# A change to a kernel

A Trainium2 kernel in raw Bass. Each change is traced through the code before it is run; then its result is given, and at the end why.

## The inputs

From the reference program:

~~~python
D_MODEL = 1024
BATCH = 1
SEQ = 1024
DEPTH = 1
N_META = 16
GRID_W = 64
HEAD_DIM = 64
N_Q_HEADS = 8
N_KV_HEADS = 2
GQA_GROUP = N_Q_HEADS // N_KV_HEADS
ATTN_WIDTH = N_Q_HEADS * HEAD_DIM
KV_WIDTH = N_KV_HEADS * HEAD_DIM
FOURIER_GROUPS = 8
FOURIER_GROUP_DIM = 64
FOURIER_WIDTH = FOURIER_GROUPS * FOURIER_GROUP_DIM
MIX_WIDTH = FOURIER_WIDTH + ATTN_WIDTH
IN_WIDTH = 2 * FOURIER_WIDTH + ATTN_WIDTH + 2 * KV_WIDTH + ATTN_WIDTH
SPLIT_POINTS = (FOURIER_WIDTH, 2 * FOURIER_WIDTH, 2 * FOURIER_WIDTH + ATTN_WIDTH,
                2 * FOURIER_WIDTH + ATTN_WIDTH + KV_WIDTH,
                2 * FOURIER_WIDTH + ATTN_WIDTH + 2 * KV_WIDTH)
Q_BLOCK = 128
ROPE_THETA = 10000.0
AXIS_ROT_DIM = HEAD_DIM // 2
AXIS_N_FREQ = AXIS_ROT_DIM // 2
EPS = 1e-6
ATT_HEADS = 8
ATT_WIDTH = ATT_HEADS * HEAD_DIM
CONV_GROUPS = 8
CONV_WIDTH = D_MODEL - ATT_WIDTH
CONV_K = 3
FFN_CONV_K = 3
D_FF = 2816
RMS_EPS = 1e-6
_drawn_inputs = setup_inputs
def setup_inputs(seed=0):
    out = dict(first_inputs(seed))
    for name, value in second_inputs(seed + 1).items():
        if name != "x":
            out[name + "_2"] = value
    return out
def setup_inputs(seed=0):
    import zlib
    import numpy as np
    out = dict(_drawn_inputs(seed))
    spreads = {}
    factors = {'b_fmix': 4.271, 'q_norm_g': 8.0, 'k_norm_g': 8.0}
    for name, (base, spread) in spreads.items():
        noise = np.random.default_rng([zlib.crc32(name.encode()), seed]).standard_normal(out[name].shape)
        drawn = base * np.exp(spread * noise) if base else spread * noise
        out[name] = __import__('jax').numpy.asarray(drawn.astype(out[name].dtype))
    for name, factor in factors.items():
        out[name] = (out[name] * factor).astype(out[name].dtype)
    return out
~~~

## The kernel

This version passes the check below. Parts that the changes do not touch are left out, as marked.

~~~python
from contextlib import ExitStack
import concourse.bass as bass
import numpy as np
from concourse import mybir
F32 = mybir.dt.float32
F32R = mybir.dt.float32r
ALU = mybir.AluOpType
ACT = mybir.ActivationFunctionType
AX = mybir.AxisListType.X
P = 128
D = 1024
KT = D // P
N_TOK = 1024
TT = N_TOK // P
# ... lines 15 to 17 left out
DH = 64
HEADS = 8
KV_HEADS = 2
GROUP = HEADS // KV_HEADS
FW = 512
# ... lines 23 to 31 left out
KTILES = 9
FF = 2816
FT = FF // P
PAIR = 2 * P
PAIRS = HEADS * TT // 2
NEG = -2.0 ** 100
# ... lines 38 to 44 stand in the diff
CONVS = [[(kind, f) for kind in ("cc", "cx", "cb")] for f in range(4)]
BESIDE = (CONVS[0][1:] + GATES[0:3] + CONVS[1][:1] + CONVS[1][1:] + GATES[3:6] + CONVS[2][:1]
          + CONVS[2][1:] + GATES[6:10] + CONVS[3][:1] + CONVS[3][1:] + GATES[10:])
SEGMENTS = (6, 6, 7, 8)
UNIT = 2 * KT * 3
HALF_UNIT = UNIT // 2
COVER = 20
AHEAD = 3 * UNIT + COVER
# ... lines 53 to 61 stand in the diff
C_MIX = C_V2 + 4
C_BR = C_MIX + 9 + len(BESIDE)
C_OUT2 = C_BR + KT
C_UP = C_OUT2 + 8
# ... lines 66 to 71 left out
T_DFT = T_FIN + 2 * NF
T_KV = T_DFT + 32
T_Q = T_KV + KTILES
T_OUT = T_Q + TT
T_V2 = T_OUT + 2 * TT
T_OUT2 = T_V2 + TT
U_FGATE = 0
U_AGATE = 4
U_UP = 8
N_U = 0
N_A1 = N_U + KTILES
# ... lines 83 to 163 left out
def two_block_kernel(nc, a, const, scratch, out):
    ctx = ExitStack()
    with ctx:
        S = {name: ctx.enter_context(nc.semaphore(name)) for name in SEMS}
        TM = tm_signals()
        base = (nc.sbuf_base + 63) // 64 * 64
        def at(name, shape, first, dt=F32):
            size = int(np.prod(shape[1:]))
            assert first + size <= TOP, (name, first + size, TOP)
            return nc.alloc_sbuf_tensor_at(name, shape, dt, offset=base + 4 * first)
# ... lines 174 to 177 left out
        IDENT = at("ident", [P, P], c0)
        VEC = at("vectors", [P, 3, VROWS], c0 + 128)
        SS = at("sumsq", [P, 16], c0 + 288)
# ... lines 181 to 185 left out
        RSTD = at("rstd", [P, 16], c0 + 384)
# ... lines 187 to 195 left out
        R2 = A0 + 17408
# ... lines 197 to 209 left out
        FC = at("f_in", [P, 2, 2, NF, FW], R2, F32R)
        DE = at("dft", [P, 2, 2, 4, HALF], R1, F32R)
        TAILR = at("dft_tail_raw", [P, 4, HALF], R2 + 10240)
        TAIL = at("dft_tail", [P, 2, 4, HALF], R2 + 11280, F32R)
        CWRAW = at("channel_raw", [P, 2, P], R2 + 19456)
        WBD = at("w_fmix_blocks", [P, 4, P], R2 + 19712)
        CW = at("channel_w", [P, 2, 2, 4, P], R2 + 20224, F32R)
        ROPER = at("rope_raw", [P, 2, KTILES, DH], R2 + 16416)
# ... lines 218 to 237 stand in the diff
        OT = at("attended", [P, 4, PAIR], T0 + 3624)
        PT = at("probs_t", [P, 2, KTILES, 4 * P], R1, F32R)
        MIXA = at("mixed_a", [P, 2, 4, N_TOK], R1 + 9216, F32R)
        MFR = at("mixed_f_raw", [P, 4, N_TOK], R2)
        MIXF = at("mixed_f", [P, 2, 4, N_TOK], R1, F32R)
        H = at("h", [P, TT, D], R2)
# ... lines 244 to 263 left out
        CTC = (at("conv_hi", [P, 4, N_TOK], B + 4096, F32R), at("conv_lo", [P, 4, N_TOK], B, F32R))
        ATR = at("att_raw", [P, 4, N_TOK], B + 17408)
        ATC = (at("att_hi", [P, 4, N_TOK], B + 8192, F32R), at("att_lo", [P, 4, N_TOK], B + 17408, F32R))
# ... lines 267 to 273 left out
        SIDE = at("w_side", [P, 2, 2, SLOT], R2 + 17408, F32R)
        UB = at("up_buf", [P, 2, N_TOK], c1)
        A4 = at("ffn_in", [P, 2, KT, N_TOK], R1, F32R)
        FFT = at("ffn_mid", [P, FT, N_TOK], TOP - FT * N_TOK)
        FS = at("ffn_split", [P, 2, 2, N_TOK], R1, F32R)[:, :, :, 0:FW]
# ... lines 279 to 282 left out
        PB = ctx.enter_context(nc.psum_tensor("psum", [P, 8, 512], F32))
        def pair(d):
            return PB[:, 2 * d:2 * d + 2, :].rearrange("p b n -> p (b n)")
# ... lines 286 to 292 stand in the diff
            return r.bitcast(F32)
        def tokens_of(u):
            return (META + P * u, P) if u < TT else (0, META)
        def pair_place(p):
            r = DH * (p // 4 % 2)
            return slice(r, r + DH), slice(PAIR * (p % 4), PAIR * (p % 4) + PAIR), p % 4
        def turned(i):
            return sum(stick_tile(x) // 4 + 1 for x in range(i))
        def down_ready(eng, half, t):
            if t < 3:
                eng.wait_ge(S["dn_mm"], 3 * half + t + 1)
            else:
                eng.wait_ge(S["w_used"], C_DOWN + FT * (half + 1))
# ... lines 306 to 316 left out
        def mix_ready(eng, u, h):
            if h:
                eng.wait_ge(S["w_used"], C_MIX + u + 1)
# ... lines 320 to 329 left out
        scratch = dict(scratch)
        for name, shape in (("gates", (2, D, N_TOK)), ("att", (512, N_TOK)), ("conv", (512, N_TOK))):
            scratch[name] = nc.dram_tensor(f"scratch_{name}", shape, F32, kind="Internal").ap()
# ... lines 333 to 351 left out
        def _(sp):
# ... lines 353 to 357 left out
            for n, c in enumerate(ORDER):
                if c == 2:
                    small_loads(sp)
                if c == C_BR:
# ... lines 362 to 365 left out
                    for f in range(3):
                        sp.dma_start(ATR[:, f, :], scratch["att"][P * f:P * f + P, :]).then_inc(S["as_in"], 16)
                if c == C_BR + 1:
                    sp.wait_ge(S["z_mm"], STEPS)
                    sp.wait_ge(S["cv_st"], 64)
                    for f in range(4):
                        sp.dma_start(CTR[:, f, :], scratch["conv"][P * f:P * f + P, :]).then_inc(S["ct_in"], 16)
                if n >= 2:
                    sp.wait_ge(S["w_split"], n - 1)
# ... lines 375 to 379 left out
                for first, src in parts:
# ... lines 381 to 384 left out
                    sp.dma_start(dst, src).then_inc(S[f"w_staged{n % 2}"], 16)
            with sp.Fori(1, FT) as j:
                for s in range(2):
                    sp.wait_ge(S["w_split"], j * 2 + (C_UP + s - 1))
# ... lines 389 to 391 left out
            for half in range(2):
                with sp.Fori(0, FT // 2) as j:
                    for s in range(2):
                        sp.wait_ge(S["w_split"], j * 2 + (C_DOWN + FT * half + s - 1))
# ... lines 396 to 398 left out
        def _(pool):
            def split(c, s, hi, lo, width, staged, free):
                pool.wait_ge(S[f"w_staged{s}"], staged)
                if free is not None:
                    pool.wait_ge(S["w_used"], free)
                w = width - 8
                pool.tensor_tensor(hi[:, w:width], WS[:, s, w:width], ZERO[:, :], ALU.add)
                pool.tensor_scalar(hi[:, 0:w], WS[:, s, 0:w], 1.0, 0.0, ALU.mult, ALU.add).then_inc(S["w_hi"], 1)
                pool.wait_ge(S["w_hi"], c + 1)
                pool.tensor_tensor(lo[:, 0:width], WS[:, s, 0:width], plain(hi[:, 0:width]),
# ... lines 409 to 415 stand in the diff
                split(c, c % 2, *slot(c), w_dram[c][0], staged[c % 2], c - 3 if c >= 4 else None)
            def run(c_from, c_to, parts):
                whole = (c_to - c_from) // 4 * 4
# ... lines 419 to 442 left out
        def _(pe):
            n_nt, n_tm, n_fm = 0, 0, 0
            def settle(nt=0, tm=0, fm=0):
                for name, count in (("nt_free", nt), ("tm_free", tm), ("fm_free", fm)):
                    if count:
                        pe.wait_ge(S[name], count)
            def three(dst, sh, sl, mh, ml, first, last):
                pe.matmul(dst, sh, mh, start=first, stop=False)
                pe.matmul(dst, sh, ml, start=False, stop=False)
                return pe.matmul(dst, sl, mh, start=False, stop=last)
            def transpose_tile(n, n0, first_use, rows=P):
                pe.wait_ge(S["nt_xn"], n + 1)
                if n - first_use >= 2:
                    pe.wait_ge(S["nt_free"], n - 1)
                for k in range(KT):
                    ins = pe.transpose(pair_tiles(n % 2)[:, k, 0:rows], XN[first_use][0:rows, n % 2, P * k:P * k + P],
                                       IDENT[0:rows, 0:rows])
                ins.then_inc(S["nt_mm"], 1)
            def tm_units(t0, units, c0, chunks, ncols, stat, before=None, after=None, follows=False, lead=1):
                def part(u, j):
                    n, ins = t0 + u, None
                    if j == 0:
                        if before is not None:
                            before(u)
                        if u >= 4 or follows:
                            pe.wait_ge(S["tm_free"], n - 3)
                    if u == 0:
                        pe.wait_ge(S["w_split"], turn_of(c0 + j) + 1)
                    mh, ml = slot(c0 + j)
                    for q in range(WCH // ncols):
                        k = j * (WCH // ncols) + q
                        sh, sl = stat(u, k)
                        ins = three(PB[0:sh.shape[1], tm_bank(n), 0:ncols], sh, sl, mh[:, q * ncols:(q + 1) * ncols],
                                    ml[:, q * ncols:(q + 1) * ncols], k == 0, k == KT - 1)
                    if u == units - 1:
                        ins.then_inc(S["w_used"], 1)
                    elif j == chunks - 1:
                        ins.then_inc(S["tm_mm"], 1)
                for j in range(chunks):
                    for u in range(lead):
                        part(u, j)
                if after is not None:
                    for u in range(lead):
                        after(u)
                for u in range(lead, units - 2):
                    for j in range(chunks):
                        part(u, j)
                    if after is not None:
                        after(u)
                for j in range(chunks):
                    part(units - 2, j)
                    part(units - 1, j)
# ... lines 495 to 512 stand in the diff
            pe.wait_ge(S["vec_in"], 48)
            for i in range(3):
                ins = pe.transpose(PB[:, 7, VROWS * i:VROWS * (i + 1)], VROW[:, i, :], IDENT[0:VROWS, 0:VROWS])
            ins.then_inc(S["vec_t"], 1)
            settle(nt=KTILES)
# ... lines 518 to 523 left out
            def fold_stat(u, k):
                h, first, rows = folded(u)
                if u % NF == 0:
                    pe.wait_ge(S["fold_done"], KT * h + k + 1)
# ... lines 528 to 530 left out
            pe.wait_ge(S["tm_free"], 2 * NF)
            for h in range(2):
                for kind in range(2):
                    c = C_DFT + 2 * h + kind
                    pe.wait_ge(S["w_split"], c + 1)
                    mh, ml = slot(c)
                    for ct in range(4):
                        n = T_DFT + 16 * h + 4 * kind + ct
                        pe.wait_ge(S["tm_free"], n - 3)
                        for i in range(NF):
                            sh, sl = (FC[:, x, kind, i, P * ct:P * ct + P] for x in range(2))
# ... lines 542 to 544 left out
                        ins.then_inc(S["w_used"] if ct == 3 else S["tm_mm"], 1)
                pe.wait_ge(S["tm_free"], T_DFT + 16 * h + 8)
                pe.wait_ge(S["cw_done"], 2)
                for j in range(4):
                    for kind in range(2):
                        n = T_DFT + 16 * h + 8 + 2 * j + kind
# ... lines 551 to 597 stand in the diff
                    if i:
                        pe.wait_ge(S["sc_exp"], 3 * i - 2 + b)
# ... lines 600 to 613 left out
            def attend(p, part):
# ... lines 615 to 619 left out
                dst = PB[:, 6 + p % 2, 0:PAIR]
                for kt in (range(5), range(5, KTILES))[part]:
                    ph, pl = (PT[:, x, kt, PAIR * (p % 2):PAIR * (p % 2) + PAIR] for x in range(2))
                    pe.matmul(dst, VV[:, kt, g, 0:P], ph, start=kt == 0, stop=False)
                    pe.matmul(dst[0:DH, :], VV[:, kt, g, P:P + DH], ph, start=False, stop=False)
                    ins = pe.matmul(dst, VV[:, kt, g, 0:P], pl, start=False, stop=kt == KTILES - 1)
# ... lines 626 to 638 stand in the diff
            def mix_stat(u, k):
                if u == 0 and k < 4:
                    pe.wait_ge(S["mf_done"], k + 1)
                elif u == 0 and k == 4:
# ... lines 643 to 646 left out
            tm_units(T_OUT + TT, TT, C_OUT + 4, 4, FW, mix_stat, follows=True, lead=2,
                     after=lambda u: transpose_tile(N_A2 + u - LAG, N_A2, N_A2) if u >= LAG else None)
# ... lines 649 to 652 left out
            tm_units(T_V2, TT, C_V2, 4, FW, a2_stat, follows=True,
                     before=lambda u: pe.wait_ge(S["nt_free"], N_A2 + u + 1),
                     after=lambda u: transpose_tile(N_A2 + TT - LAG + u, N_A2, N_A2) if u < LAG else None)
            settle(tm=T_OUT2)
            at_unit, at_matmul = 0, 0
            def mix(count):
                nonlocal at_unit, at_matmul
                for _ in range(count):
                    h, m = divmod(at_matmul, UNIT // 2)
                    k, x = divmod(m, 3)
                    if at_matmul == 0:
                        pe.wait_ge(S["w_split"], C_MIX + at_unit + 1)
# ... lines 665 to 667 left out
                    sh, sl = slot(C_MIX + at_unit)
                    mh, ml = a2_half(k, h)
                    ins = pe.matmul(mix_bank(h), (sl if x == 2 else sh)[:, P * k:P * k + P], ml if x == 1 else mh,
                                    start=m == 0, stop=m == UNIT // 2 - 1)
                    if m == UNIT // 2 - 1:
                        ins.then_inc(S["w_used" if h else "mix_half"], 1)
# ... lines 674 to 737 left out
            def branch(f, br):
                m, ready, first = ((CTC, "ct_done", 4), (ATC, "as_done", 0))[br]
# ... lines 740 to 753 left out
                sh, sl = slot(C_BR + f)
# ... lines 755 to 773 left out
            tm_units(T_OUT2 + TT, TT, C_OUT2 + 4, 4, FW, mr_stat, follows=True, lead=2,
                     after=lambda u: transpose_tile(N_A4 + u - LAG, N_A4, N_A4) if u >= LAG else None)
            def up_half(s, h, beside=False):
                for k in range(KT):
                    sh, sl = (SIDE[:, s, 0, :], SIDE[:, s, 1, :]) if beside else slot(C_UP + s)
# ... lines 779 to 805 left out
            for half in range(2):
                def down(j, s, first=False, last=False):
# ... lines 808 to 811 left out
                    for t in ((2, 3, 0, 1) if first and not half else range(4)):
# ... lines 813 to 817 left out
                        sh, sl = (FS[:, s % 2, x, P * t:P * t + P] for x in range(2))
# ... lines 819 to 832 left out
        def _(act):
# ... lines 834 to 839 left out
            def link(ins):
                act.wait_ge(S["a_chain"], mark(ins))
            def load_tables():
                act.add_instruction(mybir.InstLoadActFuncSet(
                    name=nc.get_next_instruction_name(), act_func_set_id=EXP_AND_LN,
                    engine=mybir.EngineType.Activation, ins=[], outs=[]))
# ... lines 846 to 858 left out
            def ready(n):
                name, value = TM[n]
                act.wait_ge(S[name], value)
# ... lines 862 to 890 left out
            for j in range(2 * KT):
# ... lines 892 to 894 left out
                act.activation(AF[:, 0, k, FOLDS * h:FOLDS * h + n], FSUM[:, j % 2, 0:n], ACT.Copy).then_inc(S["fold_hi"], 1)
            act.wait_ge(S["cw_mm"], 1)
            for i in range(2):
                act.activation(CW[:, 0, i, :, :], PB[:, i, :].rearrange("p (j n) -> p j n", j=4),
                               ACT.Copy).then_inc(S["cw_hi"], 1)
            act.wait_ge(S["tail_in"], 16)
            act.activation(TAIL[:, 0, :, :], TAILR[:, :, :], ACT.Copy).then_inc(S["tail_hi"], 1)
            act.wait_ge(S["fpad"], 1)
            for u in range(2 * NF):
                h, _, rows = folded(u)
                ready(T_FIN + u)
                act.activation(FC[0:rows, 0, h, u % NF, :], PB[0:rows, tm_bank(T_FIN + u), :],
                               ACT.Copy).then_inc(S["tm_hi"], 1)
            for h in range(2):
                for m in range(8):
# ... lines 910 to 913 left out
                    act.activation(DE[:, 0, m // 4, m % 4, :], PB[:, tm_bank(n), 0:HALF], ACT.Copy).then_inc(S["tm_hi"], 1)
                if h:
                    act.wait_ge(S["w_used"], C_DFT + 4)
                    load_tile(N_A1, 0, x_tile(0))
                    load_tile(N_A1, 1, x_tile(1))
                for j in range(4):
                    n = T_DFT + 16 * h + 8 + 2 * j
                    ready(n)
                    if j >= 2 or h:
# ... lines 923 to 928 stand in the diff
                first, rows = tokens_of(t)
                if t + 2 < KTILES:
                    load_tile(N_A1, t + 2, x_tile(t + 2), n + 1)
# ... lines 932 to 959 stand in the diff
                    first, rows = tokens_of(u - 1)
# ... lines 961 to 967 stand in the diff
                    ready(n)
                    act.activation(SQ[:, (KTILES + u) % 2, :], PB[:, tm_bank(n), :], ACT.Square).then_inc(S["pr_sq"], 1)
                    guess(P, 8 * ((KTILES + u) % 2), HEADS, 1.0 / DH, True)
                if u:
# ... lines 972 to 988 stand in the diff
                act.dma_start(AG[r:r + DH, b % 2, :], scratch["a_gate"][DH * h:DH * h + DH, FW * c:FW * c + FW])\
                   .then_inc(S[f"ag_in{b % 2}"], 16)
            def probs_hi(i, groups=range(3)):
# ... lines 992 to 994 left out
                for g in groups:
# ... lines 996 to 999 left out
                    act.activation(PT[0:rows, 0, kts, P * t:P * t + P],
                                   PB[0:rows, 3 + g, 0:P * (4 if g < 2 else 1)].rearrange("p (k n) -> p k n", n=P),
                                   ACT.Copy).then_inc(S["pt_hi"], 1)
            def row_sum_inv(p):
# ... lines 1004 to 1007 left out
                link(act.activation(rc, PB[DH:P, 6 + p % 2, 0:PAIR], ACT.Ln))
                act.activation(rc, rc, ACT.Exp, scale=-1.0).then_inc(S["o_inv"], 1)
            def attended_hi(p):
                row, col, buf = pair_place(p)
                act.wait_ge(S["o_out"], p + 1)
# ... lines 1013 to 1023 stand in the diff
                if i:
                    probs_hi(i - 1, range(2))
# ... lines 1026 to 1035 left out
                if i == HEADS * TT // 2 + 2:
                    act.dma_start(MFR[:, :, :], scratch["mixed_f"].rearrange("(k p) n -> p k n", p=P)).then_inc(S["mf_in"], 16)
# ... lines 1038 to 1043 left out
            for f in range(4):
                if f >= 2:
                    attended_hi(PAIRS - 4 + f)
                act.activation(MIXF[:, 0, f, :], MFR[:, f, :], ACT.Copy).then_inc(S["mf_hi"], 1)
# ... lines 1048 to 1054 left out
            for m in range(2, TT + 2):
                act.wait_ge(S["tm_free"], T_OUT + m - 1)
                load_residual(m)
            def hi_of_tile(n, dst, t):
                act.wait_ge(S["nt_mm"], n + 1)
                act.activation(dst[:, 0, :, P * t:P * t + P], pair_tiles(n % 2), ACT.Copy).then_inc(S["nt_hi"], 1)
            load_tables()
            for s in range(TT + LAG):
                if s < TT:
                    act.wait_ge(S["tm_free"], T_OUT + TT + s + 1)
# ... lines 1065 to 1155 left out
            def store_attended(p):
                row = slice(DH * (p // 4 % 2), DH * (p // 4 % 2) + DH)
                first, col = DH * (p // 4), P * (stick_tile(2 * p) // 2 * 2)
# ... lines 1159 to 1274 left out
            def mid_hi(half, j, s):
                if half or not isinstance(j, int) or j >= 2:
                    act.wait_ge(S["w_used"], j + (C_DOWN + FT * half - 1))
                src = FFT[:, j, FW * half:FW * half + FW] if isinstance(j, int) else \
# ... lines 1279 to 1324 left out
        def _(v):
# ... lines 1326 to 1331 left out
            def link(ins):
                v.wait_ge(S["v_chain"], mark(ins))
# ... lines 1334 to 1341 left out
            def ready(n):
                name, value = TM[n]
                v.wait_ge(S[name], value)
# ... lines 1345 to 1406 left out
            for u in range(2 * NF):
                h, _, rows = folded(u)
                v.wait_ge(S["tm_hi"], u + 1)
                v.tensor_tensor(FC[0:rows, 1, h, u % NF, :], PB[0:rows, tm_bank(T_FIN + u), :],
                                plain(FC[0:rows, 0, h, u % NF, :]), ALU.subtract).then_inc(S["tm_free"], 1)
            for h in range(2):
                for m in range(8):
                    n = T_DFT + 16 * h + m
                    v.wait_ge(S["tm_hi"], 2 * NF + 8 * h + m + 1)
                    v.tensor_tensor(DE[:, 1, m // 4, m % 4, :], PB[:, tm_bank(n), 0:HALF],
                                    plain(DE[:, 0, m // 4, m % 4, :]), ALU.subtract).then_inc(S["tm_free"], 1)
                skip = META - 1 if h == 0 else 0
                drop = 0 if h == 0 else 1
                for j in range(4):
# ... lines 1421 to 1424 left out
                    v.tensor_tensor(FT1[:, j, k0 + skip - META:k0 + HALF - META], CHA[:, j % 2, skip:HALF],
                                    PB[:, tm_bank(n + 1), skip:HALF], ALU.subtract).then_inc(S["tm_free"], 1)
                    last = POS - k0 - META
                    v.tensor_tensor(FT1[:, j, last:last - (HALF - drop):-1], CHA[:, j % 2, 0:HALF - drop],
                                    PB[:, tm_bank(n + 1), 0:HALF - drop], ALU.add).then_inc(S["tm_free"], 1)
            for t in range(KTILES + 1):
                if t < KTILES:
                    rows = tokens_of(t)[1]
                    n = N_A1 + t
                    v.wait_ge(S[f"nt_in{n % 2}"], 16 * (t // 2 + 1))
# ... lines 1435 to 1466 stand in the diff
                                     ROPE[0:rows, 2 * q + 1, t, :].rearrange("p (f e) -> p f e", e=2).unsqueeze(1)
# ... lines 1468 to 1510 stand in the diff
                    rows = P if g < 2 else META
                    kts = slice(4 * g, min(4 * g + 4, KTILES))
                    v.wait_ge(S["pt_hi"], 3 * i + g + 1)
# ... lines 1514 to 1516 left out
            def attended(p):
                row, col, buf = pair_place(p)
                b = p // 2
                v.wait_ge(S["o_inv"], p + 1)
                if p == 0:
                    v.wait_ge(S["gate_stored"], 112)
# ... lines 1523 to 1527 left out
                v.tensor_tensor(OT[row, buf, :], OT[row, buf, :], AG[row, b % 2, PAIR * (p % 2):PAIR * (p % 2) + PAIR],
                                ALU.mult).then_inc(S["o_out"], 1)
            def attended_lo(p):
                row, col, buf = pair_place(p)
                v.wait_ge(S["o_hi"], p + 1)
                v.tensor_tensor(MIXA[row, 1, p // 8, col], OT[row, buf, :], plain(MIXA[row, 0, p // 8, col]),
                                ALU.subtract).then_inc(S["o_lo"], 1)
            for i in range(HEADS * TT):
                v.wait_ge(S["sc_mm"], i + 1)
# ... lines 1537 to 1542 stand in the diff
                if i:
                    probs_lo(i - 1, range(2))
# ... lines 1545 to 1562 left out
            def residual(m):
# ... lines 1564 to 1566 left out
                v.tensor_tensor(H[:, u, FW * c:FW * c + FW], PB[:, tm_bank(T_OUT + m), :], XR[:, m % 2, :],
                                ALU.add).then_inc(S["tm_free"], 1)
# ... lines 1569 to 1571 left out
            for s in range(TT + LAG):
# ... lines 1573 to 1580 left out
                if s < TT:
                    v.scalar_tensor_tensor(out=H[:, s, :], in0=H[:, s, :], scalar=RX[:, s:s + 1], in1=GF[:, :],
                                           op0=ALU.mult, op1=ALU.mult).then_inc(S["x1_out"], 1)
# ... lines 1584 to 1711 left out
            def up_steps(i, last):
                for s in range(4):
# ... lines 1714 to 1718 left out
                    w1, w0 = (VEC[:, x, bass.ds(i * 2 + (q + FT * g), 1)] for x in (1, 0))
# ... lines 1720 to 1725 left out
                    if g:
                        v.wait_ge(S["up_g"], i * 2 + (q + 1))
                        v.tensor_tensor(FFT[:, bass.ds(i * 2 + q, 1), :].rearrange("p a n -> p (a n)"), UB[:, 0, :],
                                        UB[:, 1, :], ALU.mult).then_inc(S["up_f"], 1)
            def mid_lo(half, j, s):
                v.wait_ge(S["dn_hi"], j + (FT * half + 1))
                src = FFT[:, j, FW * half:FW * half + FW] if isinstance(j, int) else \
                    FFT[:, bass.ds(j, 1), FW * half:FW * half + FW].rearrange("p a n -> p (a n)")
                v.tensor_tensor(FS[:, s, 1, :], src, plain(FS[:, s, 0, :]), ALU.subtract).then_inc(S["dn_lo"], 1)
# ... lines 1735 to 1737 left out
            def finish(half, s):
# ... lines 1739 to 1743 left out
                v.tensor_tensor(Y2[:, s, :], Y2[:, s, :], XF[:, m % 2, :], ALU.add).then_inc(S["f_out"], 1)
# ... lines 1745 to 1766 left out
def weight_chunks(a, const):
    def token_major(w, first, n):
        per = WCH // n
        v = w.rearrange("(k p) n -> p k n", p=P)
        return [(WCH, [(0, v[:, per * j:per * j + per, first:first + n])]) for j in range(KT // per)]
    def feature_tile(w, first):
        return (WCH, [(0, w.rearrange("(k p) n -> p k n", p=P)[:, :, first:first + P])])
# ... lines 1774 to 1781 stand in the diff
    first = {"q": 0, "k": 512, "cb": 1536, "cc": 2048, "cx": 2560, "ga": 3072, "gc": 4096}
    out += [feature_tile(w2, first[kind] + P * f) for kind, f in MIX]
    branches = [a[k][0].rearrange("(k p) n -> p k n", p=P) for k in ("w_att_branch_2", "w_conv_branch_2")]
    out += [(WCH, [(FW * i, b[:, :, P * f:P * f + P]) for i, b in enumerate(branches)]) for f in range(KT)]
    out += token_major(a["w_out_2"][0], 0, FW) + token_major(a["w_out_2"][0], FW, FW)
    assert len(out) == C_UP
    return out
def constants():
# ... lines 1790 to 1794 left out
    row, col = j // grid - (N_TOK // grid) // 2, j % grid - grid // 2
# ... lines 1796 to 1825 left out
def kernel(**inputs):
# ... lines 1827 to 1837 left out
    scratch = {name: nc.dram_tensor(f"scratch_{name}", shape, F32, kind="Internal").ap()
# ... lines 1839 to 1843 left out
~~~

## The check

Each version is built for the chip and then run in the instruction-level simulator with its race detector on. The run must end, and the outputs must be finite and agree with the reference within bounds. A version can fail by a data race, a semaphore race, a deadlock, NaN or inf, wrong values, a read of memory that it has not written, or a refusal by the build. The simulator fills memory that was never written with NaN and refuses most reads of bytes that still belong to an earlier tile.

## Change 1, to the kernel above

~~~diff
--- before.py
+++ after.py
@@ -38,7 +38,8 @@
 LAG = 3
 VROWS = FT * 2 + 4 + 4
 EXP_AND_LN = 6
-A_GATE_PAIRS = (2, 0, 1, 3)
+F_GATE_PAIRS = (1, 2, 3, 1)
+A_GATE_PAIRS = (2, 3, 2, 3)
 GATE1 = 1792
 STEPS = HEADS * TT
 GATES = [(kind, f) for f in range(KT) for kind in ("ga", "gc")]
@@ -53,9 +54,9 @@
 LAST = 20
 C_FIN = 0
 C_DFT = C_FIN + 4
-C_FGATE = C_DFT + 4
-C_KV = C_FGATE + 4
-C_Q = C_KV + 2
+C_KV = C_DFT + 4
+C_FGATE = C_KV + 2
+C_Q = C_FGATE + 4
 C_AGATE = C_Q + 4
 C_OUT = C_AGATE + 4
 C_V2 = C_OUT + 8
@@ -218,20 +219,26 @@
         GAINS = at("qk_gains", [P, 2, DH], R2 + 17568)
         VROW = at("vector_rows", [VROWS, 3, P], R2 + 17696)
         CHA = at("channel_a", [P, 2, HALF], R1 + 4160)
-        FT1 = at("f_out", [P, 4, N_TOK], R2 + 15360)
+        FT1 = at("f_out", [P, 4, N_TOK], R2 + 15824)
         A1 = at("u", [P, 2, KT, POS], R1, F32R)
-        GE = at("gate_e", [P, 2, N_TOK], R2 + 10240)
+        KSQ = at("k_square", [P, 2, FW], R2)
+        KYN = at("k_normed", [P, FW], R2 + 1024)
+        KYC = at("k_times_cos", [P, FW], R2 + 1536)
+        KYS = at("k_times_sin", [P, FW], R2 + 2048)
+        KRQ = at("k_rotated", [P, 2, FW], R2 + 2560)
+        GE = at("gate_e", [P, 2, N_TOK], R2 + 3584)
+        KV = at("k_v", [P, KTILES, PAIR], R2 + 5632)
         QS = at("q_stack", [P, HEADS, N_TOK], R2, F32R)
         KHH = at("k_hi_hi", [P, KV_HEADS, KEYS], R2 + 8192, F32R)
         KLL = at("k_lo_lo", [P, KV_HEADS, KEYS], R2 + 10280, F32R)
         VV = at("v_hi_ones_lo", [P, KTILES, KV_HEADS, 3 * DH], R2 + 12368, F32R)
         T0 = R2 + 15824
-        SQ = at("square", [P, 2, FW], T0)
-        YN = at("normed", [P, FW], T0 + 1024)
-        YC = at("times_cos", [P, FW], T0 + 1536)
-        YS = at("times_sin", [P, FW], T0 + 2048)
-        RQ = at("rotated", [P, 2, FW], T0 + 2560)
-        GE2 = at("gate_e2", [P, 2, N_TOK], T0 + 3584)
+        YN = at("normed", [P, FW], T0)
+        YC = at("times_cos", [P, FW], T0 + 512)
+        YS = at("times_sin", [P, FW], T0 + 1024)
+        SQ = at("square", [P, 2, FW], T0 + 4144)
+        RQ = at("rotated", [P, 2, FW], T0 + 5168)
+        GE2 = at("gate_e2", [P, 2, N_TOK], T0 + 2088)
         PR = at("probs", [P, 2, KEYS], T0)
         AG = at("a_gate", [P, 2, FW], T0 + 2088)
         RC = at("row_sum_inv", [DH, FW], T0 + 3112)
@@ -286,7 +293,9 @@
         def pair_tiles(d):
             return PB[:, 2 * d:2 * d + 2, :].rearrange("p b (k n) -> p (b k) n", n=P)
         def tm_bank(n):
-            return 4 + n % 4
+            return 4 + (n + (T_Q <= n < T_OUT)) % 4
+        def turned_k(u):
+            return PB[0:DH, u % 2, 0:PAIR].rearrange("p (g n) -> p g n", n=P)
         def slot(c):
             return WR[:, c % 4, 0, :], WR[:, c % 4, 1, :]
         def plain(r):
@@ -409,7 +418,7 @@
                                    ALU.subtract).then_inc(S["w_split"], 1)
             pool.memset(ZERO[:, :], 0.0).then_inc(S["zero_set"], 1)
             pool.wait_ge(S["zero_set"], 1)
-            peeled = C_FGATE + 2
+            peeled = C_KV + 2
             staged = [0, 0]
             for c in range(peeled):
                 staged[c % 2] += 16 * len(w_dram[c][1])
@@ -495,18 +504,18 @@
                 if after is not None:
                     after(units - 2)
                     after(units - 1)
-            def fm_unit(n, wait, c, mov, banks=None):
-                banks = n % 4 if banks is None else banks
+            def fm_unit(c, mov, banks, between=None):
                 pe.wait_ge(S["w_split"], c + 1)
-                if wait:
-                    pe.wait_ge(S["fm_free"], n - 3)
                 sh, sl = slot(c)
                 for h in range(2):
                     for k in range(KT):
                         mh, ml = mov(k, h)
                         ins = three(PB[:, 2 * banks + h, :], sh[:, P * k:P * k + P], sl[:, P * k:P * k + P],
                                     mh, ml, k == 0, k == KT - 1)
-                return ins
+                        if h == 1 and k == KT - 1:
+                            ins.then_inc(S["w_used"], 1)
+                        if between is not None:
+                            between(KT * h + k)
             pe.wait_ge(S["consts"], 16 * N_CONSTS)
             for t in range(KTILES):
                 transpose_tile(N_U + t, N_U, N_U, tokens_of(t)[1])
@@ -551,47 +560,71 @@
                         pe.wait_ge(S["tm_free"], n - 3)
                         three(PB[:, tm_bank(n), 0:HALF], CW[:, 0, kind, j, :], CW[:, 1, kind, j, :],
                               DE[:, 0, kind, j, :], DE[:, 1, kind, j, :], True, True).then_inc(S["tm_mm"], 1)
-            for t in range(KTILES):
-                transpose_tile(N_A1 + t, N_A1, N_A1, tokens_of(t)[1])
             def a1_half(k, h):
                 return (A1[:, x, k, META + FW * h:META + FW * (h + 1)] for x in range(2))
             def a1_stat(u, k):
                 first, rows = tokens_of(u)
                 return A1[:, 0, k, first:first + rows], A1[:, 1, k, first:first + rows]
-            settle(nt=N_A1 + KTILES, tm=T_KV)
-            for f in range(4):
-                fm_unit(U_FGATE + f, False, C_FGATE + f, a1_half).then_inc(S["w_used"], 1)
-            settle(fm=4)
+            def kv_unit(u):
+                rows = tokens_of(u)[1]
+                pe.wait_ge(S["nt_free"], N_A1 + u + 1)
+                if u >= 4:
+                    pe.wait_ge(S["tm_free"], T_KV + u - 3)
+                for j in range(2):
+                    if u == 0:
+                        pe.wait_ge(S["w_split"], C_KV + j + 1)
+                    mh, ml = slot(C_KV + j)
+                    for q in range(4):
+                        sh, sl = a1_stat(u, 4 * j + q)
+                        ins = three(PB[0:rows, tm_bank(T_KV + u), 0:PAIR], sh, sl, mh[:, PAIR * q:PAIR * (q + 1)], ml[:, PAIR * q:PAIR * (q + 1)],
+                                    j == 0 and q == 0, j == 1 and q == 3)
+                    if u == KTILES - 1:
+                        ins.then_inc(S["w_used"], 1)
+                    elif j:
+                        ins.then_inc(S["tm_mm"], 1)
             def turn_k(u):
                 rows = tokens_of(u)[1]
                 pe.wait_ge(S["pr_rope"], u + 1)
                 if u >= 2:
                     pe.wait_ge(S["kv_kll"], 2 * (u - 1))
                 for g in range(KV_HEADS):
-                    ins = pe.transpose(pair_tiles(u % 2)[0:DH, g, 0:rows], RQ[0:rows, u % 2, DH * g:DH * g + DH],
-                                       IDENT[0:rows, 0:rows])
+                    ins = pe.transpose(turned_k(u)[:, g, 0:rows], KRQ[0:rows, u % 2, DH * g:DH * g + DH], IDENT[0:rows, 0:rows])
                 ins.then_inc(S["pr_t"], 1)
             def turn_q(u):
                 pe.wait_ge(S["pr_rope"], KTILES + u + 1)
                 if u >= 2:
                     pe.wait_ge(S["pr_done"], u - 1)
+                elif u == 0:
+                    pe.wait_ge(S["kv_kll"], 2 * KTILES)
+                else:
+                    pe.wait_ge(S["fm_free"], U_FGATE + 4)
                 for g in range(HEADS):
                     ins = pe.transpose(pair_tiles(u % 2)[0:DH, g, :], RQ[:, (KTILES + u) % 2, DH * g:DH * g + DH],
                                        IDENT[:, :])
                 ins.then_inc(S["pr_t"], 1)
-            tm_units(T_KV, KTILES, C_KV, 2, 256, a1_stat, after=lambda u: turn_k(u - 1) if u else None)
-            turn_k(KTILES - 1)
-            pe.wait_ge(S["kv_kll"], 2 * KTILES)
-            tm_units(T_Q, TT, C_Q, 4, FW, a1_stat, after=lambda u: turn_q(u - 1) if u else None)
+            settle(tm=T_KV)
+            for t in range(KTILES):
+                transpose_tile(N_A1 + t, N_A1, N_A1, tokens_of(t)[1])
+                if t:
+                    kv_unit(t - 1)
+            kv_unit(KTILES - 1)
             for f in range(4):
-                if f < 2:
-                    settle(tm=T_Q + TT - 1 + f)
-                if f:
-                    pe.wait_ge(S["pr_done"], TT - 2 + min(f, 2))
-                fm_unit(U_AGATE + f, False, C_AGATE + f, a1_half, A_GATE_PAIRS[f]).then_inc(S["w_used"], 1)
-                if f == 0:
-                    turn_q(TT - 1)
-            settle(fm=7)
+                if f == 1:
+                    settle(tm=T_Q)
+                elif f == 3:
+                    settle(fm=U_FGATE + 1)
+                fm_unit(C_FGATE + f, a1_half, F_GATE_PAIRS[f],
+                        lambda m: turn_k(4 * f + m // 4) if m % 4 == 3 and 4 * f + m // 4 < KTILES else None)
+            settle(fm=U_FGATE + 3)
+            tm_units(T_Q, TT, C_Q, 4, FW, a1_stat, after=lambda u: turn_q(u - 1) if 0 < u < TT - 1 else None)
+            settle(tm=T_Q + TT - 2)
+            fm_unit(C_AGATE, a1_half, A_GATE_PAIRS[0])
+            turn_q(TT - 2)
+            settle(tm=T_Q + TT)
+            fm_unit(C_AGATE + 1, a1_half, A_GATE_PAIRS[1])
+            turn_q(TT - 1)
+            settle(fm=U_AGATE + 1)
+            fm_unit(C_AGATE + 2, a1_half, A_GATE_PAIRS[2])
             def scores(i):
                 h, t = divmod(i, TT)
                 for b in range(3):
@@ -626,13 +659,18 @@
                 if part:
                     ins.then_inc(S["av_mm"], 1)
             pe.wait_ge(S["kdup"], 2)
+            pe.wait_ge(S["pr_done"], TT)
             scores(0)
-            settle(fm=8)
+            settle(fm=U_AGATE + 2)
+            fm_unit(C_AGATE + 3, a1_half, A_GATE_PAIRS[3])
+            settle(fm=U_AGATE + 3)
             for i in range(1, HEADS * TT + 3):
                 if i < HEADS * TT:
                     scores(i)
                 if i <= HEADS * TT:
                     turn_probs(i - 1)
+                if i == 3:
+                    settle(fm=U_AGATE + 4)
                 if i >= 3:
                     attend((i - 3) // 2, (i - 3) % 2)
             pe.wait_ge(S["o_out"], PAIRS)
@@ -923,6 +961,10 @@
                         act.wait_ge(S["tm_free"], n - 2 if j >= 2 else T_DFT + 16)
                     act.activation(CHA[:, j % 2, :], PB[:, tm_bank(n), 0:HALF], ACT.Identity,
                                    bias=VEC[:, 0, nf + 4 + j:nf + 5 + j]).then_inc(S["ch_a"], 1)
+            def kv_copy(u):
+                rows = tokens_of(u)[1]
+                ready(T_KV + u)
+                act.activation(KV[0:rows, u, :], PB[0:rows, tm_bank(T_KV + u), 0:PAIR], ACT.Copy).then_inc(S["tm_free"], 1)
             act.wait_ge(S["tm_free"], T_KV)
             for t in range(KTILES):
                 n = N_A1 + t
@@ -932,28 +974,17 @@
                 act.wait_ge(S["nt_mm"], n + 1)
                 act.activation(A1[:, 0, :, first:first + rows], pair_tiles(n % 2)[:, :, 0:rows],
                                ACT.Copy).then_inc(S["nt_hi"], 1)
-            for f in range(4):
-                act.wait_ge(S["w_used"], C_FGATE + f + 1)
-                if f >= 2:
-                    act.wait_ge(S["gate_out"], f - 1)
-                act.activation(GE[:, f % 2, :], pair(f), ACT.Sigmoid).then_inc(S["gate_sig"], 1)
-                if f:
-                    act.wait_ge(S["gate_out"], f)
-                    act.dma_start(scratch["mixed_f"][P * (f - 1):P * f, :], FT1[:, f - 1, :]).then_inc(S["gate_stored"], 16)
-            act.wait_ge(S["gate_out"], 4)
-            act.dma_start(scratch["mixed_f"][3 * P:4 * P, :], FT1[:, 3, :]).then_inc(S["f_gate_last"], 16)
-            load_tables()
-            act.wait_ge(S["gate_stored"], 48)
+                if t:
+                    kv_copy(t - 1)
+            kv_copy(KTILES - 1)
             act.wait_ge(S["vv_set"], 3)
             for u in range(KTILES + 1):
                 if u < KTILES:
                     rows = tokens_of(u)[1]
-                    n = T_KV + u
                     col = 8 * (u % 2)
-                    ready(n)
-                    act.activation(SQ[0:rows, u % 2, 0:P], PB[0:rows, tm_bank(n), 0:P], ACT.Square).then_inc(S["pr_sq"], 1)
-                    act.activation(VV[0:rows, u, :, 0:DH],
-                                   PB[0:rows, tm_bank(n), P:2 * P].rearrange("p (g d) -> p g d", g=KV_HEADS),
+                    act.wait_ge(S["tm_free"], T_KV + u + 1)
+                    act.activation(KSQ[0:rows, u % 2, 0:P], KV[0:rows, u, 0:P], ACT.Square).then_inc(S["pr_sq"], 1)
+                    act.activation(VV[0:rows, u, :, 0:DH], KV[0:rows, u, P:2 * P].rearrange("p (g d) -> p g d", g=KV_HEADS),
                                    ACT.Copy).then_inc(S["kv_vhi"], 1)
                     guess(rows, col, KV_HEADS, 1.0 / DH, True)
                 if u:
@@ -961,7 +992,18 @@
                     act.wait_ge(S["pr_t"], u)
                     for x in range(2):
                         act.activation(KHH[DH * x:DH * x + DH, :, first:first + rows],
-                                       pair_tiles((u - 1) % 2)[0:DH, 0:KV_HEADS, 0:rows], ACT.Copy).then_inc(S["kv_khh"], 1)
+                                       turned_k(u - 1)[:, :, 0:rows], ACT.Copy).then_inc(S["kv_khh"], 1)
+            for f in range(4):
+                act.wait_ge(S["w_used"], C_FGATE + f + 1)
+                if f >= 2:
+                    act.wait_ge(S["gate_out"], f - 1)
+                act.activation(GE[:, f % 2, :], pair(F_GATE_PAIRS[f]), ACT.Sigmoid).then_inc(S["gate_sig"], 1)
+                if f:
+                    act.wait_ge(S["gate_out"], f)
+                    act.dma_start(scratch["mixed_f"][P * (f - 1):P * f, :], FT1[:, f - 1, :]).then_inc(S["gate_stored"], 16)
+            load_tables()
+            act.wait_ge(S["gate_out"], 4)
+            act.dma_start(scratch["mixed_f"][3 * P:4 * P, :], FT1[:, 3, :]).then_inc(S["f_gate_last"], 16)
             for u in range(TT + 1):
                 if u < TT:
                     n = T_Q + u
@@ -972,17 +1014,23 @@
                     act.wait_ge(S["pr_t"], KTILES + u)
                     act.activation(QS[0:DH, :, P * (u - 1):P * u], pair_tiles((u - 1) % 2)[0:DH, :, :],
                                    ACT.Copy).then_inc(S["pr_hi"], 1)
+            act.wait_ge(S["gate_stored"], 48)
             act.wait_ge(S["f_gate_last"], 16)
-            for f in range(4):
+            def a_gate(f):
                 act.wait_ge(S["w_used"], C_AGATE + f + 1)
                 if f >= 2:
                     act.wait_ge(S["gate_stored"], 48 + 16 * (f - 1))
                 act.activation(GE2[:, f % 2, :], pair(A_GATE_PAIRS[f]), ACT.Sigmoid).then_inc(S["gate_sig"], 1)
-                if f:
-                    act.wait_ge(S["gate_out"], 4 + f)
-                    act.dma_start(scratch["a_gate"][P * (f - 1):P * f, :], GE2[:, (f - 1) % 2, :]).then_inc(S["gate_stored"], 16)
-            act.wait_ge(S["gate_out"], 8)
-            act.dma_start(scratch["a_gate"][3 * P:4 * P, :], GE2[:, 1, :]).then_inc(S["gate_stored"], 16)
+            def store_a_gate(f):
+                act.wait_ge(S["gate_out"], 4 + f + 1)
+                act.dma_start(scratch["a_gate"][P * f:P * f + P, :], GE2[:, f % 2, :]).then_inc(S["gate_stored"], 16)
+            a_gate(0)
+            a_gate(1)
+            store_a_gate(0)
+            a_gate(2)
+            load_tables()
+            store_a_gate(1)
+            store_a_gate(2)
             def load_a_gate(b):
                 h, c = divmod(b, 2)
                 r = DH * (h % 2)
@@ -1013,11 +1061,14 @@
                 act.activation(MIXA[row, 0, p // 8, col], OT[row, buf, :], ACT.Copy).then_inc(S["o_hi"], 1)
                 if p % 2 and p // 2 + 2 < 2 * HEADS:
                     load_a_gate(p // 2 + 2)
-            load_tables()
             for i in range(HEADS * TT):
                 if i == 1:
+                    a_gate(3)
+                    load_tables()
                     act.wait_ge(S["pt_zero"], 1)
                 if i == 2:
+                    store_a_gate(3)
+                if i == 4:
                     act.wait_ge(S["gate_stored"], 112)
                     load_a_gate(0)
                     load_a_gate(1)
@@ -1435,32 +1486,27 @@
                     normalise(N_A1, t, XIN[N_A1][0:rows, n % 2, :], RX[0:rows, t:t + 1], rows)
                 if t:
                     lo_of_tile(N_A1 + t - 1, A1, *tokens_of(t - 1))
-            for f in range(4):
-                e = GE[:, f % 2, :]
-                v.wait_ge(S["gate_sig"], f + 1)
-                v.tensor_tensor(e, pair(f), e, ALU.mult).then_inc(S["fm_free"], 1)
-                v.wait_ge(S["fm_free"], f + 1)
-                v.tensor_tensor(FT1[:, f, :], FT1[:, f, :], e, ALU.mult).then_inc(S["gate_out"], 1)
-            v.wait_ge(S["gate_stored"], 48)
             v.memset(plain(VV[:, TT, :, :]), 0.0).then_inc(S["vv_set"], 1)
             v.memset(plain(VV[:, 0:TT, :, DH:2 * DH]), 1.0).then_inc(S["vv_set"], 1)
             v.wait_ge(S["vv_set"], 1)
             v.memset(plain(VV[0:META, TT, :, DH:2 * DH]), 1.0).then_inc(S["vv_set"], 1)
-            def rotate(n, m, q, t, rows, nh):
+            def rotate(m, square, rows, nh):
                 w, col = nh * DH, 8 * (m % 2)
                 heads = lambda b: b.rearrange("p (g d) -> p g d", d=DH)
                 v.wait_ge(S["pr_sq"], m + 1)
-                v.reduce_sum(SS[0:rows, col:col + nh], heads(SQ[0:rows, m % 2, 0:w]), AX).then_inc(S["rs_ss"], 1)
-                return w, col, heads
-            def rotate_rest(n, m, q, t, rows, nh):
+                v.reduce_sum(SS[0:rows, col:col + nh], heads(square[0:rows, m % 2, 0:w]), AX).then_inc(S["rs_ss"], 1)
+            def rotate_rest(n, m, q, t, rows, nh, src, YN, YC, YS, RQ):
                 w, col = nh * DH, 8 * (m % 2)
                 heads = lambda b: b.rearrange("p (g d) -> p g d", d=DH)
                 pairs = lambda b: b.rearrange("p (g f e) -> p g f e", f=DH // 2, e=2)
                 refine(rows, col, nh, 1.0 / DH, RSTD)
-                v.tensor_tensor(heads(YN[0:rows, 0:w]), heads(PB[0:rows, tm_bank(n), 0:w]),
-                                RSTD[0:rows, col:col + nh].unsqueeze(2).broadcast_to([rows, nh, DH]),
-                                ALU.mult).then_inc(S["tm_free"], 1)
-                v.wait_ge(S["tm_free"], n + 1)
+                ins = v.tensor_tensor(heads(YN[0:rows, 0:w]), heads(src[0:rows, 0:w]),
+                                      RSTD[0:rows, col:col + nh].unsqueeze(2).broadcast_to([rows, nh, DH]), ALU.mult)
+                if q == 0:
+                    ins.then_inc(S["tm_free"], 1)
+                    v.wait_ge(S["tm_free"], n + 1)
+                else:
+                    link(ins)
                 mark(v.tensor_tensor(heads(YC[0:rows, 0:w]), heads(YN[0:rows, 0:w]),
                                      ROPE[0:rows, 2 * q, t, :].unsqueeze(1).broadcast_to([rows, nh, DH]), ALU.mult))
                 link(v.tensor_tensor(pairs(YS[0:rows, 0:w]), pairs(YN[0:rows, 0:w])[:, :, :, ::-1],
@@ -1468,43 +1514,50 @@
                                      .broadcast_to([rows, nh, DH // 2, 2]), ALU.mult))
                 if m >= 2:
                     v.wait_ge(S["pr_t"], m - 1)
-                elif m == 0:
-                    v.wait_ge(S["f_gate_last"], 16)
                 v.tensor_tensor(RQ[0:rows, m % 2, 0:w], YC[0:rows, 0:w], YS[0:rows, 0:w], ALU.add).then_inc(S["pr_rope"], 1)
             for u in range(KTILES + 1):
                 if u < KTILES:
                     rows = tokens_of(u)[1]
-                    rotate(T_KV + u, u, 1, u, rows, KV_HEADS)
+                    rotate(u, KSQ, rows, KV_HEADS)
                     v.wait_ge(S["kv_vhi"], u + 1)
                     mark(v.tensor_tensor(VV[0:rows, u, :, 2 * DH:3 * DH],
-                                         PB[0:rows, tm_bank(T_KV + u), P:2 * P].rearrange("p (g d) -> p g d", g=KV_HEADS),
+                                         KV[0:rows, u, P:2 * P].rearrange("p (g d) -> p g d", g=KV_HEADS),
                                          plain(VV[0:rows, u, :, 0:DH]), ALU.subtract))
-                    rotate_rest(T_KV + u, u, 1, u, rows, KV_HEADS)
+                    rotate_rest(T_KV + u, u, 1, u, rows, KV_HEADS, KV[:, u, :], KYN, KYC, KYS, KRQ)
                 if u:
                     first, rows = tokens_of(u - 1)
                     v.wait_ge(S["kv_khh"], 2 * u)
                     for x in range(2):
                         v.tensor_tensor(KLL[DH * x:DH * x + DH, :, first:first + rows],
-                                        pair_tiles((u - 1) % 2)[0:DH, 0:KV_HEADS, 0:rows],
+                                        turned_k(u - 1)[:, :, 0:rows],
                                         plain(KHH[0:DH, :, first:first + rows]), ALU.subtract).then_inc(S["kv_kll"], 1)
             v.wait_ge(S["kv_kll"], 2 * KTILES)
             for b in (KHH, KLL):
                 v.tensor_copy(b[:, :, POS:KEYS], plain(b[:, :, 0:KEYS - POS])).then_inc(S["kdup"], 1)
+            for f in range(4):
+                e = GE[:, f % 2, :]
+                v.wait_ge(S["gate_sig"], f + 1)
+                v.tensor_tensor(e, pair(F_GATE_PAIRS[f]), e, ALU.mult).then_inc(S["fm_free"], 1)
+                v.wait_ge(S["fm_free"], f + 1)
+                v.tensor_tensor(FT1[:, f, :], FT1[:, f, :], e, ALU.mult).then_inc(S["gate_out"], 1)
+            v.wait_ge(S["gate_stored"], 48)
             for u in range(TT + 1):
                 if u < TT:
-                    rotate(T_Q + u, KTILES + u, 0, u, P, HEADS)
-                    rotate_rest(T_Q + u, KTILES + u, 0, u, P, HEADS)
+                    rotate(KTILES + u, SQ, P, HEADS)
+                    rotate_rest(T_Q + u, KTILES + u, 0, u, P, HEADS, PB[:, tm_bank(T_Q + u), :], YN, YC, YS, RQ)
                 if u:
                     cols = slice(P * (u - 1), P * u)
                     v.wait_ge(S["pr_hi"], u)
                     v.tensor_tensor(QS[DH:P, :, cols], pair_tiles((u - 1) % 2)[0:DH, :, :], plain(QS[0:DH, :, cols]),
                                     ALU.subtract).then_inc(S["pr_done"], 1)
-            for f in range(4):
+            def a_gate(f):
                 e = GE2[:, f % 2, :]
                 v.wait_ge(S["gate_sig"], 4 + f + 1)
                 v.tensor_tensor(e, pair(A_GATE_PAIRS[f]), e, ALU.mult).then_inc(S["fm_free"], 1)
                 v.wait_ge(S["fm_free"], 4 + f + 1)
                 v.tensor_scalar(e, e, 1.0, None, ALU.mult).then_inc(S["gate_out"], 1)
+            for f in range(3):
+                a_gate(f)
             def probs_lo(i, groups=range(3)):
                 t = i % 4
                 for g in groups:
@@ -1537,6 +1590,7 @@
                 v.tensor_reduce(NB[:, i % 2:i % 2 + 1], PB[:, 0:3, 0:KPART], mybir.AxisListType.XY,
                                 ALU.min).then_inc(S["sc_max"], 1)
                 if i == 0:
+                    a_gate(3)
                     v.wait_ge(S["w_used"], C_OUT)
                     v.memset(plain(PT[:, :, KTILES - 1, :]), 0.0).then_inc(S["pt_zero"], 1)
                     v.wait_ge(S["pt_zero"], 1)
@@ -1774,8 +1828,9 @@
     w1, w2 = a["w_in"][0], a["w_in_2"][0]
     out = token_major(w1, 0, FW)
     out += [(SLOT, [(0, const["dft_main"][i])]) for i in range(4)]
+    out += token_major(w1, 1536, 256)
     out += [feature_tile(w1, FW + P * f) for f in range(4)]
-    out += token_major(w1, 1536, 256) + token_major(w1, 1024, FW)
+    out += token_major(w1, 1024, FW)
     out += [feature_tile(w1, GATE1 + P * f) for f in range(4)]
     out += token_major(a["w_out"][0], 0, FW) + token_major(a["w_out"][0], FW, FW)
     out += token_major(w2, 1024, FW)
~~~

### Trace

1. The hunks in order.
 - Pairs: `F_GATE_PAIRS` is new, `A_GATE_PAIRS = (2, 3, 2, 3)`.
 - Chunks: C_KV=8, C_FGATE=10, C_Q=14 (`N_FIN` 4 and DFT 4 come first).
 - SBUF: FT1 moves to R2+15824. KSQ, KYN, KYC, KYS, KRQ, GE and KV are placed in R2..R2+7936. YN, YC, YS, SQ, RQ and GE2 move within T0.
 - PSUM: `tm_bank` shifts by one for the Q tiles, and `turned_k` uses banks 0 and 1.
 - Pool: `peeled = C_KV + 2`.
 - PE: `fm_unit` takes `between`. K/V units interleave with the A1 transposes, `turn_k` sits inside the F gates, and A gates 0 to 2 surround the last `turn_q`. A gate 3 follows `scores(0)`.
 - Scalar queue: `kv_copy`, the K loop before the F gates, and A gates split into `a_gate` and `store_a_gate`.
 - Vector: the same reordering.
 - `weight_chunks`: K/V precedes the F gates.

2. Chunk order. `token_major(w1, 1536, 256)` gives two chunks, at 8 and 9; the four F-gate chunks are 10 to 13, Q is 14 to 17, A is 18 to 21. `peeled` is 10 before and after. PE increments `w_used` in the order K/V, F, Q, A, so `c - 3` still frees the right slot. The body of `tm_signals` is left out; the count of `tm_mm` increments is unchanged (8 for K/V, 7 for Q). This agrees.

3. SBUF overlaps. FT1 covers R2+15824..19920, over CWRAW and part of WBD. Can FT1 be written while those are live? PE's channel matmul waits `cw_done` 2, after the matmul that reads CWRAW and WBD, and FT1's writer waits on that channel result. VV covers 12368..15824, ending where FT1 begins, so dropping the `gate_stored` wait before VV's memsets is sound. YN, YC and YS (T0..T0+1536) lie on FT1 rows 0 and 1, and the vector queue waits `gate_stored` 48 first. GE2 (T0+2088..4136) lies on FT1 rows 2 and 3; the scalar queue waits both 48 and `f_gate_last` 16. SQ and RQ start at T0+4144, past FT1's end at T0+4096. The address of XIN and XN for N_A1 is left out, so KV against those buffers cannot be settled here.

4. K/V interleave. PE runs T0, T1, kv0, T2, kv1, and so on to T8, kv7, kv8. kv_unit(0) waits `nt_free` N_A1+1, which the vector queue gives in its t=1 trip after the scalar queue's hi of tile 0. The scalar queue does hi(t), then kv_copy(t-1); kv(t-1) was issued right after T(t). No cycle appears at t=1, 4 or 8. From u=4 the bank is guarded by `tm_free` T_KV+u-3. K's YN multiply now uses `link`, and only `q == 0` increments `tm_free`, so the total at T_Q stays 9 more than T_KV.

5. K turning. `between` fires at m=3,7,11,15: turn_k 0..3 in gate 0, 4..7 in gate 1, 8 in gate 2. Banks 0 and 1 differ from pairs 1, 2 and 3. Tile u waits `kv_kll` 2(u-1), so tile u-2 is fully read. The scalar queue runs its K loop before the F sigmoids, matching PE. Gate 3 reuses pair 1 after `settle(fm=U_FGATE+1)`; vector reaches F gate 0 after turn_k(8), which PE issued in gate 2. No cycle.

6. Q and A banks. The old pair 2 with `T_Q+TT-1` fits T_Q=51, so the shifted banks are 4+u%4. A gate 0 takes banks 4 and 5, last used by Q tiles 4 and 5; `settle(tm=T_Q + TT - 2)` covers them. A gate 1 takes 6 and 7 after all of Q. A gate 2 waits fm 5, A gate 3 fm 6. `scores(0)` uses banks 0 to 2 after `pr_done` TT. turn_probs(0) comes after fm 7, and attend after `settle(fm=U_AGATE + 4)` at i=3. QS overwrites the K buffers and GE after the scalar queue's wait on `gate_out` 4. These hold.

7. Table loads. The K loop's `guess` now precedes the sigmoids, and `load_tables` follows the F gates, A gates 0 to 2 and A gate 3. Later Exp and Ln uses therefore follow a load. What was active before the K loop lies in left-out lines.

8. A-gate stores and `gate_stored`. On the scalar queue: `a_gate(0)`, `a_gate(1)`, `store_a_gate(0)`, `a_gate(2)`, `load_tables()`, `store_a_gate(1)`, `store_a_gate(2)`, and at i=1 `a_gate(3)`. Each store does `.then_inc(S["gate_stored"], 16)`. The value is exactly 48 before the first. a_gate(2) waits `48 + 16 * (f - 1)` = 64; only store 0 is issued by then, so 64 means store 0 is complete. This one closes.

9. a_gate(3) waits 48+32 = 80. Which stores are issued by then? Stores 0, 1 and 2: the final value of what is in flight is 96, not 80. Does store 2 wait for store 1? It waits only `gate_out` 7, a vector increment for gate 2, which says nothing of store 1's DMA. Nothing printed between them waits on `gate_stored`; `ready` and the score waits concern other semaphores. So from 64, store 1 and store 2 can each bring part of the 16: 8 from one and 8 from the other reach 80.

10. Does queue order save it? Both are issued on one queue. The Trainium skill's DMA page says a DMA's increments come from up to 16 engines that finish independently, that two DMAs in flight on one semaphore can satisfy an intermediate wait before the first has landed, and that completion is not FIFO per issuing engine. So 80 does not identify store 1.

11. What rests on that wait: `act.activation(GE2[:, f % 2, :], pair(A_GATE_PAIRS[f]), ACT.Sigmoid)` with f=3 writes GE2[:,1], which store 1 is reading. In the old code the f=3 wait for 80 came before store 2 was issued (the store of f-1 followed the sigmoid), so only stores 0 and 1 could reach it. The new order removed that. The neighbouring alternating semaphores `nt_in` and `ag_in0/1` keep one in-flight transfer per count.

12. Remaining waits: `gate_stored` 48 comes after exactly three F stores, with the fourth on `f_gate_last`; 112 at i=4 equals all seven stores. AG and OT wait on 112. A gate 3 cannot deadlock: PE issues its matmuls after scores(0) with fm 6 and needs nothing from the scalar queue beyond gates already issued, and vector does a_gate(3) in its i=0 trip after the reduction that the scalar queue's first exp needs.

13. Finding: banks, chunk order and blocking order close; the wait for 80 on `gate_stored` does not. It can be met by mixed increments of stores 1 and 2, whatever timing the run has, so the ambiguity is in the program order itself. The overwrite of GE2[:,1] is its consequence and ranks behind it. The forecast is a semaphore race at A gate 3's wait.

Verdict before the run: it fails with a semaphore race (chance of passing: 7 in 100).

### Result

The version failed with a semaphore race.

~~~text
SemaphoreRace: Activation (I-10874) waits for semaphore $151 gate_stored >= 80, which can be met by Activation (I-10865) (incremented it to 80) and also by Activation (I-10867) (incremented it to 96): on hardware the wait may pass after either.
~~~

## Trying a fix

Step 9 found it: I-10874 is `a_gate(3)`'s wait for 80, I-10865 `store_a_gate(1)`, I-10867 `store_a_gate(2)`, which takes `gate_stored` to 96. With both stores in flight on `gate_stored`, the wait must count both. Asking for 96 there keeps the new order; gate 2's 64 stays exact.

~~~diff
--- before.py
+++ after.py
@@ -1020,5 +1020,5 @@
                 act.wait_ge(S["w_used"], C_AGATE + f + 1)
                 if f >= 2:
-                    act.wait_ge(S["gate_stored"], 48 + 16 * (f - 1))
+                    act.wait_ge(S["gate_stored"], 64 if f == 2 else 96)
                 act.activation(GE2[:, f % 2, :], pair(A_GATE_PAIRS[f]), ACT.Sigmoid).then_inc(S["gate_sig"], 1)
             def store_a_gate(f):
~~~

At `a_gate(3)` exactly six stores have been issued on `gate_stored`, so 96 needs all of them, store 1 of `GE2[:,1]` included. Store 3 follows that wait, and 112 still counts seven. Store 2 needs only `gate_out` 7, given before, so no cycle arises. What remains is a hidden fault in left-out lines, such as the buffers beside `KV` or the active table set; that risk is moderate. Chance of passing: 87 in 100.

The patched version passed the check.

The run confirms in the simulator that 96, the total of the six stores issued by then, removes the race; the patched version was not run on a chip. The patch cures the fault and keeps the change's order. It gives up an overlap: gate 3 now also waits for store 2, which reads `GE2[:, 0, :]`, a row that gate 3 does not write. The printed code shows no other place to mend.

## Why change 1 failed

In the earlier kernel the f=3 wait for 80 preceded the issue of store 2, so only store 1 could bring that value.

The rule is in the Trainium skill's DMA page: a DMA's 16 increments come from engines that finish independently, so two DMAs in flight can fill an intermediate count together. A chip could therefore pass the wait while store 1 still reads the row that the sigmoid overwrites (not run).

The trace in hindsight. Steps 8 to 11 decided it.

Step 1 takes the name `N_FIN` from no printed line; the count of 4 is right, by `C_DFT = C_FIN + 4`.

The result settles the doubt over `gate_stored`. The patched version, which changes only that wait, also bears out the remaining orders in the simulator, among them KV's place against buffers whose addresses step 3 found left out. No run tests the table sets of step 7 alone. Step 2 leaned on the unseen `tm_signals`.

To carry over. When transfers that share one DMA semaphore are moved ahead of a wait, recount what is issued before that wait: a threshold below that total, with two transfers in flight, does not show that the earlier one is complete.
